# A change to a kernel

A Trainium2 kernel in Tile. Each change is traced through the code before it is run; then its result is given, and at the end why.

## The inputs

From the reference program:

~~~python
D_MODEL = 2048
BATCH = 1
SEQ = 512
DEPTH = 1
SWA_Q_HEADS = 32
SWA_KV_HEADS = 4
SWA_HEAD_DIM = 64
SWA_WINDOW = 128
SWA_BLOCK = 128
ROPE_THETA = 500000.0
ROPE_DIM = SWA_HEAD_DIM // 4
DN_K_HEADS = 16
DN_V_HEADS = 32
DN_HEAD_K = 128
DN_HEAD_V = 128
DN_CONV = 4
DN_CHUNK = 64
EPS = 1e-6
SWA_Q = SWA_Q_HEADS * SWA_HEAD_DIM
SWA_KV = SWA_KV_HEADS * SWA_HEAD_DIM
DN_KEY = DN_K_HEADS * DN_HEAD_K
DN_VAL = DN_V_HEADS * DN_HEAD_V
DN_CONV_CH = 2 * DN_KEY + DN_VAL
IN_SIZES = (SWA_Q, SWA_KV, SWA_KV, SWA_Q, DN_CONV_CH, DN_VAL, DN_V_HEADS, DN_V_HEADS, D_MODEL, D_MODEL)
IN_WIDTH = sum(IN_SIZES)
kernel_name = "hybrid_swa_sink_gated_deltanet_adaln"
_drawn_inputs = setup_inputs
def setup_inputs(seed: int = 0) -> dict:
    key = jax.random.key(seed)
    ks = jax.random.split(key, 20)
    D = D_MODEL
    nrm = jax.random.normal
    x = nrm(ks[0], (BATCH, SEQ, D), jnp.float32)
    c = nrm(ks[1], (BATCH, D), jnp.float32)
    offs = jax.random.randint(ks[2], (BATCH, 1), 0, 4096, dtype=jnp.int32)
    positions = (jnp.arange(SEQ, dtype=jnp.int32)[None, :] + offs).astype(jnp.int32)
    w_ada = nrm(ks[3], (DEPTH, D, 3 * D), jnp.float32) * (0.5 * D ** -0.5)
    b_ada = nrm(ks[4], (DEPTH, 3 * D), jnp.float32) * 0.01
    norm_w = 1.0 + 0.02 * nrm(ks[5], (DEPTH, D), jnp.float32)
    w_in = nrm(ks[6], (DEPTH, D, IN_WIDTH), jnp.float32) * (D ** -0.5)
    q_norm_w = 1.0 + 0.02 * nrm(ks[7], (DEPTH, SWA_HEAD_DIM), jnp.float32)
    k_norm_w = 1.0 + 0.02 * nrm(ks[8], (DEPTH, SWA_HEAD_DIM), jnp.float32)
    sinks = nrm(ks[9], (DEPTH, SWA_Q_HEADS), jnp.float32)
    conv_w = nrm(ks[10], (DEPTH, DN_CONV, DN_CONV_CH), jnp.float32) * 0.5
    a_log = jnp.log(jax.random.uniform(ks[11], (DEPTH, DN_V_HEADS), jnp.float32, 1.0, 16.0))
    dt = jnp.exp(jax.random.uniform(ks[12], (DEPTH, DN_V_HEADS), jnp.float32,
                                    float(np.log(1e-3)), float(np.log(1e-1))))
    dt_bias = dt + jnp.log(-jnp.expm1(-dt))
    dn_norm_w = 1.0 + 0.02 * nrm(ks[13], (DEPTH, DN_HEAD_V), jnp.float32)
    w_o_swa = nrm(ks[14], (DEPTH, SWA_Q, D), jnp.float32) * (SWA_Q ** -0.5)
    w_o_dn = nrm(ks[15], (DEPTH, DN_VAL, D), jnp.float32) * (DN_VAL ** -0.5)
    w_out = nrm(ks[16], (DEPTH, D, D), jnp.float32) * (D ** -0.5)
    return {"x": x, "c": c, "positions": positions, "w_ada": w_ada, "b_ada": b_ada,
            "norm_w": norm_w, "w_in": w_in, "q_norm_w": q_norm_w, "k_norm_w": k_norm_w,
            "sinks": sinks, "conv_w": conv_w, "a_log": a_log, "dt_bias": dt_bias,
            "dn_norm_w": dn_norm_w, "w_o_swa": w_o_swa, "w_o_dn": w_o_dn, "w_out": w_out}
def setup_inputs(seed=0):
    import zlib
    import numpy as np
    out = dict(_drawn_inputs(seed))
    spreads = {}
    factors = {'b_ada': 8.0,
     'norm_w': 8.0,
     'q_norm_w': 8.0,
     'k_norm_w': 8.0,
     'sinks': 8.0,
     'a_log': 2.78,
     'dn_norm_w': 8.0}
    for name, (base, spread) in spreads.items():
        noise = np.random.default_rng([zlib.crc32(name.encode()), seed]).standard_normal(out[name].shape)
        drawn = base * np.exp(spread * noise) if base else spread * noise
        out[name] = __import__('jax').numpy.asarray(drawn.astype(out[name].dtype))
    for name, factor in factors.items():
        out[name] = (out[name] * factor).astype(out[name].dtype)
    return out
~~~

## The kernel

This version passes the check below. Parts that the changes do not touch are left out, as marked.

~~~python
import math
from contextlib import ExitStack
import concourse.bass as bass
import concourse.tile as tile
from concourse import mybir
F32 = mybir.dt.float32
F32R = mybir.dt.float32r
I32 = mybir.dt.int32
AF = mybir.ActivationFunctionType
ALU = mybir.AluOpType
AX = mybir.AxisListType
PSUM = bass.MemoryType.PSUM
DRAM = bass.MemoryType.DRAM
P = 128
# ... lines 15 to 17 left out
NTB = T // P
# ... lines 19 to 22 left out
HD = 64
# ... lines 24 to 40 left out
class Layer:
# ... lines 42 to 51 left out
    def split(self, hi, lo, src):
        h = self.nc.scalar.copy(out=hi, in_=src)
        l = self.nc.vector.tensor_tensor(out=lo, in0=src, in1=hi.bitcast(F32), op=ALU.subtract)
        return h, l
    def rsqrt(self, pool, x, n, tag, bufs=None, share=None):
        nc = self.nc
        yi = pool.tile([P, n], I32, tag=share or tag + "y", name=tag + "y", bufs=bufs)
        t = pool.tile([P, n], F32, tag=share or tag + "t", name=tag + "t", bufs=bufs)
        nc.vector.tensor_scalar(out=yi, in0=x.bitcast(I32), scalar1=-0.5, scalar2=MAGIC, op0=ALU.mult, op1=ALU.add)
# ... lines 61 to 74 left out
    def pump(self):
# ... lines 76 to 85 left out
        for q in list(self.side.values()):
            if not q:
                continue
# ... lines 89 to 173 left out
    def load_job(self):
        j = self.job_load
        if j < len(self.jobs):
# ... lines 177 to 180 left out
            if self.od0 <= j < self.od1:
                own = (j - self.od0) % 3 < 2
            else:
                own = j < self.out0 or (j - self.out0) % 5 < 2
            pool, tag = (self.wraw, "raw") if own else (self.oraw, "rawo")
# ... lines 186 to 223 left out
        nc.tensor.matmul(ps, lhsT=wh, rhs=xh, start=first, stop=False)
        nc.tensor.matmul(ps, lhsT=wh, rhs=xl, start=False, stop=False)
        self.last_mm = nc.tensor.matmul(ps, lhsT=wl, rhs=xh, start=False, stop=last)
    def behind(self, ins, other=None):
        self.tc.add_manual_dep(
            ins.ins, (other or self.last_mm).ins.name, mybir.DependencyInfo(mybir.DependencyClass.NoSync, mybir.DependencyReason.DATA),
# ... lines 230 to 235 left out
    def channel_tile(self, name, xh=None, xl=None):
        xh, xl = (self.hh, self.hl) if xh is None else (xh, xl)
        ps = self.product_bank("mm")
        for kt in range(KT):
            if kt % 8 == 0:
                hi, lo = self.half(name)
            s = slice((kt % 8) * P, (kt % 8) * P + P)
# ... lines 243 to 249 left out
        ps = self.channel_tile(f"{name}{j}")
        th = self.gwk.tile([P, T], F32, tag=self.gtag, name="mth", bufs=9 if self.gtag == "w" else None)
        self.nc.scalar.activation(th, ps, AF.Tanh, scale=0.5)
# ... lines 253 to 259 left out
    def build(self):
        tc, nc, a = self.tc, self.nc, self.a
        with ExitStack() as es:
# ... lines 263 to 265 left out
            self.dnc = self.dnc_es.enter_context(tc.tile_pool(name="dnc", bufs=1, side="right"))
# ... lines 267 to 283 left out
            self.psc = self.psc_es.enter_context(tc.tile_pool(name="psc", bufs=4, space=PSUM, reuse_waits="tile"))
# ... lines 285 to 327 left out
    def startup(self, st):
# ... lines 329 to 368 left out
        nc.vector.tensor_copy(out=scr, in_=self.sc.unsqueeze(2).to_broadcast([P, KT, 32]))
# ... lines 370 to 380 left out
        def ada_sums(kt):
            t = acc[kt] = s2.tile([P, 2], F32, tag="acc", name="acc")
            for j in range(2 if kt == 0 else by_pe(kt)):
# ... lines 384 to 392 left out
                nc.scalar.copy(out=sb, in_=ada[:, o : o + P])
# ... lines 394 to 401 left out
        def adaln(kt):
# ... lines 403 to 412 left out
            made["h"] = nc.scalar.copy(out=self.hh[:, kt, :], in_=h32)
            return h32
        def low(kt, h32):
            ins = made["l"] = nc.vector.tensor_tensor(
                out=self.hl[:, kt, :], in0=h32, in1=self.hh[:, kt, :].bitcast(F32), op=ALU.subtract
# ... lines 418 to 428 left out
        for b2 in (0, 2):
# ... lines 430 to 432 left out
            for b in (b2, b2 + 1):
                xt, u = xts[b], b % 2
                nc.vector.tensor_scalar(out=xt, in0=xt, scalar1=r[:, u : u + 1], scalar2=None, op0=ALU.mult)
                for q in range(4):
# ... lines 437 to 441 left out
                    if q % 2 == 0 or b < 2:
                        self.behind(nc.scalar.copy(out=dst, in_=ps), square)
# ... lines 444 to 448 left out
        def products(kt, parts):
            f, l = kt == 0, kt == KT - 1
            wh, wl = parts
# ... lines 452 to 476 left out
        for i in range(2):
            vt = s2.tile([P, T], F32, tag="h32", name="vt")
            nc.scalar.copy(out=vt, in_=acc_v[i])
# ... lines 480 to 482 left out
    def gates(self, sp):
        nc, a, dnc = self.nc, self.a, self.dnc
        pt = self.ptp
        bd = sp.tile([P, NTB, 2 * VH], F32, name="bd")
        S = [P, NTB, VH]
# ... lines 488 to 494 left out
        pb = pt.tile([P, NTB, 2 * VH], F32, tag="tp", name="pb")
# ... lines 496 to 504 left out
        nc.vector.tensor_tensor(out=y, in0=bd[:, :, VH : 2 * VH], in1=dtb.unsqueeze(1).to_broadcast(S), op=ALU.add)
# ... lines 506 to 513 left out
        nc.vector.scalar_tensor_tensor(out=d, in0=w, scalar=-1.0, in1=u, op0=ALU.add, op1=ALU.subtract)
        nc.vector.reciprocal(out=w, in_=w)
        nc.vector.tensor_tensor(out=d, in0=d, in1=w, op=ALU.mult)
        nc.vector.tensor_tensor(out=lw, in0=lw, in1=d, op=ALU.subtract)
        nc.vector.scalar_tensor_tensor(out=y, in0=y, scalar=0.0, in1=lw, op0=ALU.max, op1=ALU.add)
        nc.vector.scalar_tensor_tensor(
            out=y, in0=y, scalar=-1.0, in1=al.unsqueeze(1).to_broadcast(S), op0=ALU.mult, op1=ALU.mult
# ... lines 521 to 523 left out
        pg = pt.tile([P, 4, P], F32, tag="tp", name="pg")
# ... lines 525 to 530 left out
        self.kd = dnc.tile(S, F32, name="kd")
        nc.scalar.activation(fl(self.kd), pg[:, 2, :], AF.Exp)
# ... lines 533 to 543 left out
        for src, dst in ((G, self.g_rows), (EG, self.eg_rows), (beta, self.b_rows)):
            yield 1
            pr = pt.tile([VH, T], F32, tag="tp", name="pr")
# ... lines 547 to 556 left out
        nc.scalar.activation(y, ps, AF.Copy, scale=w[:, 3:4])
# ... lines 558 to 567 left out
    def delta_keys(self):
# ... lines 569 to 577 left out
        with ExitStack() as sa:
            self.ptp = sa.enter_context(tc.tile_pool(name="ptp", bufs=2, space=PSUM, reuse_waits="tile"))
# ... lines 580 to 601 left out
    def delta_heads(self):
        tc, nc = self.tc, self.nc
        with ExitStack() as sb:
            self.ptp = sb.enter_context(tc.tile_pool(name="ptph", bufs=3, space=PSUM, reuse_waits="tile"))
            self.psc = sb.enter_context(tc.tile_pool(name="psch", bufs=3, space=PSUM, reuse_waits="tile"))
# ... lines 607 to 631 left out
    def keys(self, wk, g, ps):
# ... lines 633 to 636 left out
        pt = self.ptp.tile([P, T], F32, tag="tp", name="ptk")
        self.transpose4(pt, lambda c: y[:, c * P : (c + 1) * P])
        ss = self.sumsq(wk, pt)
# ... lines 640 to 645 left out
        for c in range(NTB):
            nc.scalar.activation(k[:, c, :], pt[:, c * P : (c + 1) * P], AF.Copy, scale=rk[:, c : c + 1])
# ... lines 648 to 650 left out
        pt = self.ptp.tile([P, T], F32, tag="tp", name="ptkT")
        self.transpose4(pt, lambda c: k[:, c, :])
        nc.sync.dma_start(out=self.k_d[g], in_=k.rearrange("p c d -> p (c d)"))
        kT = wk.tile([P, T], F32, tag="kT", name="kT")
        nc.scalar.copy(out=kT, in_=pt)
# ... lines 656 to 659 left out
        for c in range(NTB):
            sl = slice(c * P, (c + 1) * P)
# ... lines 662 to 666 left out
        for e in range(2):
            h = 2 * g + e
            b, hl = h // 16, h % 16
            for k2 in range(2):
                s = slice(k2 * HD, (k2 + 1) * HD)
# ... lines 672 to 674 left out
    def sumsq(self, wk, pt):
        ss = wk.tile([P, NTB], F32, tag="ss", name="ss")
        for c in range(NTB):
            junk = wk.tile([P, P], F32, tag="junk", name="junk", bufs=1)
            self.nc.scalar.activation(junk, pt[:, c * P : (c + 1) * P], AF.Square, accum_out=ss[:, c : c + 1])
# ... lines 680 to 691 left out
    def solve(self, wk, b, eng):
# ... lines 693 to 697 left out
        for k2 in range(2):
            s = slice(k2 * HD, (k2 + 1) * HD)
# ... lines 700 to 709 left out
        self.behind(eng.tensor_tensor(out=A, in0=A, in1=nb.unsqueeze(1).to_broadcast([P, HD, HD]), op=ALU.mult))
        eng.memset(A.rearrange("u j i -> u (j i)")[:, 0 : HD * HD : HD + 1], 1.0)
        for m in range(1, HD - 1):
# ... lines 713 to 716 left out
            self.behind(
                eng.tensor_tensor(
                    out=t,
                    in0=A[:, m : m + 1, m + 1 :].to_broadcast([P, m, n]),
                    in1=A[:, :m, m : m + 1].to_broadcast([P, m, n]),
# ... lines 722 to 727 left out
        for q in range(8):
# ... lines 729 to 731 left out
            self.behind(nc.scalar.copy(out=t, in_=A[:HD, :, q * 8 : (q + 1) * 8].rearrange("u j i -> u i j")))
# ... lines 733 to 737 left out
        self.behind(eng.tensor_tensor(out=A, in0=A, in1=bet.unsqueeze(2).to_broadcast([P, HD, HD]), op=ALU.mult))
        for k2 in range(2):
            s = slice(k2 * HD, (k2 + 1) * HD)
# ... lines 741 to 753 left out
        nc.scalar.activation(zh, ps, AF.Copy, scale=self.dnwh)
        th = wk.tile([P, T], F32, tag="th", name="zth")
        nc.scalar.activation(th, ps, AF.Tanh, scale=0.5)
# ... lines 757 to 759 left out
    def values(self, wk, g, e, ps, st):
# ... lines 761 to 764 left out
        pt = self.ptp.tile([P, T], F32, tag="tp", name="ptv")
        self.transpose4(pt, lambda c: y[:, c * P : (c + 1) * P])
        vt = wk.tile([P, NTB, P], F32, tag="vt", name="vt", bufs=3)
        nc.scalar.copy(out=vt.rearrange("p c d -> p (c d)"), in_=pt)
        st[f"v{e}"] = vt
    def queries(self, wk, g, ps, st):
        nc = self.nc
        sl = lambda c: slice(c * P, (c + 1) * P)
# ... lines 773 to 778 left out
        pt = self.ptp.tile([P, T], F32, tag="tp", name="ptq")
        self.transpose4(pt, lambda c: q[:, sl(c)])
        ss = self.sumsq(wk, pt)
# ... lines 782 to 792 left out
        for e in range(2):
# ... lines 794 to 799 left out
            for k2 in range(2):
                s = slice(k2 * HD, (k2 + 1) * HD)
                nc.sync.dma_start(out=t[s, :, s], in_=self.ts_d[b, k2, hl].rearrange("c j i -> j c i"))
            s = slice(e * HD, (e + 1) * HD)
# ... lines 804 to 824 left out
        py = self.ptp.tile([P, NTB, HD], F32, tag="tp", name="py")
        own = [slice(0, HD), slice(HD, P)]
        for c in range(NTB):
            for e in range(2):
                nc.tensor.matmul(py[own[1 - e], c, :], lhsT=lab[own[e], c, :], rhs=ta[own[e], c, :], start=True, stop=True)
# ... lines 830 to 836 left out
        for e in range(2):
            nc.vector.tensor_tensor(
                out=TT[e][0:HD, :, HD:P],
                in0=pu[e][0:HD],
                in1=self.neg_beta[0:HD, :, 2 * g + e].unsqueeze(2).to_broadcast([HD, NTB, HD]),
# ... lines 842 to 848 left out
    def scan(self, wk, g, k, kT, TT, qd, M, epsq, st):
        nc = self.nc
        sl = lambda c: slice(c * P, (c + 1) * P)
# ... lines 852 to 854 left out
        S = None
        for c in range(NTB):
            if c:
                pp = self.psc.tile([P, 4, P], F32, tag="sc", name="pp")[:, 0:2, :]
                nc.tensor.matmul(pp, lhsT=kT[:, sl(c)], rhs=S, start=True, stop=True)
                r = wk.tile([P, 2, P], F32, tag="r", name="r", bufs=1)
                for e in range(2):
                    nc.vector.scalar_tensor_tensor(
                        out=r[:, e, :], in0=pp[:, e, :], scalar=self.neg_eg[:, c, 2 * g + e : 2 * g + e + 1],
# ... lines 864 to 870 left out
            nc.scalar.copy(out=vn, in_=pv)
            yield 1
            if c < NTB - 1:
                vs = wk.tile([P, 2, P], F32, tag="vs", name="vs", bufs=1)
                for e in range(2):
                    nc.vector.tensor_scalar(
                        out=vs[:, e, :], in0=vn[:, e, :], scalar1=self.kd[:, c, 2 * g + e : 2 * g + e + 1],
# ... lines 878 to 881 left out
            po, pd = pod[:, 0:2, :], pod[:, 2:4, :]
            if c < NTB - 1:
                nc.tensor.matmul(pd, lhsT=k[:, c, :], rhs=vs, start=True, stop=True)
            for e in range(2):
                if c:
                    nc.tensor.matmul(po[:, e, :], lhsT=qd[e][:, c, :], rhs=S[:, e, :], start=True, stop=False)
                nc.tensor.matmul(po[:, e, :], lhsT=M[e][:, c, :], rhs=vn[:, e, :], start=c == 0, stop=True)
            nc.scalar.copy(out=osb[:, :, c, :], in_=po)
            for e in range(2):
                junk = wk.tile([P, P], F32, tag="junk", name="junk", bufs=1)
                nc.scalar.activation(junk, po[:, e, :], AF.Square, accum_out=osq[:, e, c : c + 1])
            if c < NTB - 1:
# ... lines 894 to 902 left out
                S = Sn
# ... lines 904 to 915 left out
        for e in range(2):
            of = osb[:, e]
            nc.vector.tensor_tensor(
                out=of, in0=of, in1=ro[:, e * NTB : (e + 1) * NTB].unsqueeze(2).to_broadcast([P, NTB, P]), op=ALU.mult
            )
        yield 3
        for e in range(2):
            pt = self.ptp.tile([P, T], F32, tag="tp", name="pto")
            self.transpose4(pt, lambda c: osb[:, e, c, :])
            nc.vector.tensor_tensor(out=z[e], in0=pt, in1=z[e], op=ALU.mult)
# ... lines 926 to 929 left out
    def branch_b(self, wk):
# ... lines 931 to 934 left out
        with ExitStack() as es:
# ... lines 936 to 956 left out
            ps, keep = {}, {}
            items = [(h, n, m) for h in range(2) for n in range(2) for m in range(7)]
            for h, n, m in items:
# ... lines 960 to 978 left out
                for p in range(4):
                    hi, lo = self.half(f"od{h}{n}_{m}_{p // 2}")
                    for t in range(2):
                        for k in range(2):
                            kt, cols, tsl = 2 * p + k, slice(k * T, k * T + T), slice(t * P, (t + 1) * P)
# ... lines 984 to 987 left out
                self.go(self.delta_evict(w, pf, h, n, name, dict(ps), keep), 1)
            self.drain_slow(ao)
    def delta_forms(self, wk, w, h, direct, pause):
        nc = self.nc
        lo, hi = slice(0, 256), slice(256, 512)
# ... lines 993 to 1000 left out
        for kt in range(8):
# ... lines 1002 to 1012 left out
            nc.vector.tensor_tensor(out=r0[:, hi], in0=r0[:, hi], in1=r1[:, hi], op=ALU.subtract)
# ... lines 1014 to 1017 left out
            nc.vector.scalar_tensor_tensor(
                out=r0[:, lo], in0=r0[:, hi], scalar=-1.0, in1=r0[:, lo], op0=ALU.mult, op1=ALU.subtract
            )
            put(kt, "s2", r0[:, lo])
            nc.vector.scalar_tensor_tensor(
                out=r1[:, lo], in0=r0[:, lo], scalar=-1.0, in1=r1[:, lo], op0=ALU.mult, op1=ALU.subtract
# ... lines 1024 to 1031 left out
    def form_load(self, h, f, slot):
# ... lines 1033 to 1039 left out
        for i in range(2):
            yield 2 if i else 7
            k = slice(4 * i, 4 * i + 4)
            self.split(hi[:, k, :], lo[:, k, :], lo[:, k, :].bitcast(F32))
    def delta_evict(self, w, pf, h, n, name, ps, keep):
# ... lines 1045 to 1048 left out
        if name in ("m1", "m5"):
            for t in range(2):
                keep[name, t] = w(name)
                nc.scalar.copy(out=keep[name, t], in_=b[t])
# ... lines 1053 to 1056 left out
        k1, k5 = ([keep.get((x, t)) for t in range(2)] for x in ("m1", "m5"))
        for t in range(2):
# ... lines 1059 to 1070 left out
            elif name == "m4":
                TT(out=k1[t], in0=b[t], in1=k1[t], op=ALU.subtract)
                out.append((0, 2 + t, k1[t]))
            else:
                STT(out=k5[t], in0=b[t], scalar=-1.0, in1=k5[t], op0=ALU.mult, op1=ALU.subtract)
                out.append((1, t, k5[t]))
            yield 1
        for c, t, src in out:
            cc = 2 * c + n
            if h == 0:
                yield 1
                self.behind(nc.sync.dma_start(out=self.yo_d[cc, t], in_=src))
                continue
            prev, th = w("prev"), w("th")
            nc.sync.dma_start(out=prev, in_=self.yo_d[cc, t])
            tsl = slice(t * P, (t + 1) * P)
# ... lines 1087 to 1091 left out
            pt = pf.tile([P, 4, P], F32, tag="tp", name="pty", bufs=2)
            self.transpose4(pt.rearrange("p j t -> p (j t)"), lambda j: src[:, j * P : (j + 1) * P])
            STT(out=th, in0=th, scalar=1.0, in1=pt, op0=ALU.add, op1=ALU.mult)
# ... lines 1095 to 1103 left out
    def weight_sums(self, wk):
        nc, a = self.nc, self.a
        sets = [(a["w_od"][0], self.g_d[0]), (a["w_od"][1], self.g_d[1]), (a["w_out"], self.f_d)]
        for w, dst in sets:
            for n in range(2):
                for i in range(2):
                    for h in range(2):
                        cols = slice(h * 1024, (h + 1) * 1024)
# ... lines 1112 to 1116 left out
                            yield 1.0
                        yield 8.0
                        for f, (x, y) in enumerate(((0, 1), (1, 2), (0, 2), (2, 3))):
                            self.behind(nc.vector.tensor_tensor(out=q[f], in0=q[x], in1=q[y], op=ALU.add))
                            yield 6.0
                            self.behind(nc.sync.dma_start(out=dst[n, f, i][:, cols], in_=q[f]))
                        yield 7.0
    def rope_tables(self, wk, keep):
        nc, a = self.nc, self.a
        posi = wk.tile([P, T], I32, tag="r0", name="posi", bufs=1)
        nc.sync.dma_start(out=posi, in_=a["positions"].partition_broadcast(P))
        fr = keep.tile([P, 1], F32, name="freq")
        nc.sync.dma_start(out=fr, in_=a["k_freq"])
        ang = wk.tile([P, T], F32, tag="r1", name="ang", bufs=1)
        nc.vector.tensor_copy(out=ang, in_=posi)
        nc.vector.tensor_scalar(out=ang, in0=ang, scalar1=fr, scalar2=None, op0=ALU.mult)
        n = wk.tile([P, T], F32, tag="r2", name="turns", bufs=1)
        ni = wk.tile([P, T], I32, tag="r0", name="turni", bufs=1)
        nc.vector.tensor_scalar(out=n, in0=ang, scalar1=1.0 / (2 * math.pi), scalar2=None, op0=ALU.mult)
        nc.vector.tensor_copy(out=ni, in_=n)
        nc.vector.tensor_copy(out=n, in_=ni)
        for part in (TWO_PI_HI, TWO_PI_MID, TWO_PI_LO):
            nc.vector.scalar_tensor_tensor(out=ang, in0=n, scalar=-part, in1=ang, op0=ALU.mult, op1=ALU.add)
        def wrap(t):
            for lim, cmp, by in ((math.pi, ALU.is_gt, -2 * math.pi), (-math.pi, ALU.is_lt, 2 * math.pi)):
                nc.vector.tensor_scalar(out=n, in0=t, scalar1=lim, scalar2=by, op0=cmp, op1=ALU.mult)
                nc.vector.tensor_tensor(out=t, in0=t, in1=n, op=ALU.add)
            nc.vector.tensor_scalar(out=t, in0=t, scalar1=3.1415925, scalar2=-3.1415925, op0=ALU.min, op1=ALU.max)
        wrap(ang)
        self.sin = keep.tile([P, T], F32, name="sin")
        self.cos = keep.tile([P, T], F32, name="cos")
        nc.scalar.activation(self.sin, ang, AF.Sin)
        sg = keep.tile([P, 1], F32, name="sgn")
        nc.sync.dma_start(out=sg, in_=a["k_sgn"])
        nc.vector.tensor_scalar(out=self.sin, in0=self.sin, scalar1=sg, scalar2=None, op0=ALU.mult)
        nc.vector.tensor_scalar(out=ang, in0=ang, scalar1=math.pi / 2, scalar2=None, op0=ALU.add)
        wrap(ang)
        nc.scalar.activation(self.cos, ang, AF.Sin)
    def rope(self, x, i):
        nc = self.nc
        t = self.partner[i % 2]
        for b in (0, HD):
            nc.sync.dma_start(out=t[b : b + 8], in_=x[b + 8 : b + 16])
            nc.sync.dma_start(out=t[b + 8 : b + 16], in_=x[b : b + 8])
        yield 1
        nc.gpsimd.tensor_tensor(out=x, in0=x, in1=self.cos, op=ALU.mult)
        yield 2
        nc.vector.tensor_tensor(out=t, in0=t, in1=self.sin, op=ALU.mult)
        nc.vector.tensor_tensor(out=x, in0=x, in1=t, op=ALU.add)
    def attention(self):
        tc, nc, a = self.tc, self.nc, self.a
        with ExitStack() as es:
            self.ptp = es.enter_context(tc.tile_pool(name="ptpa", bufs=2, space=PSUM, reuse_waits="tile"))
            self.psS = es.enter_context(tc.tile_pool(name="pS", bufs=3, space=PSUM, reuse_waits="tile"))
            self.gwk = es.enter_context(tc.tile_pool(name="gwka", bufs=1, reuse_waits="tile"))
            self.psO = es.enter_context(tc.tile_pool(name="pO", bufs=1, space=PSUM, reuse_waits="tile"))
            keep = es.enter_context(tc.tile_pool(name="akeep", bufs=1, reuse_waits="tile"))
            self.vtok_a = keep.tile([P, NTB, 256], F32, name="vtok_a")
            for i in range(2):
                t = keep.tile([P, T], F32, name=f"vch{i}")
                nc.sync.dma_start(out=t, in_=self.v_d[i])
                self.go(self.value_tokens(t, i), 6 + 2 * i)
            self.partner = []
            for i in range(2):
                t = keep.tile([P, T], F32, name=f"partner{i}")
                nc.gpsimd.memset(t, 0.0)
                self.partner.append(t)
            blk = keep.tile([P, P], F32, name="blk")
            nc.sync.dma_start(out=blk, in_=a["k_blk"])
            mask = keep.tile([P, P], F32, name="mask")
            nc.sync.dma_start(out=mask, in_=a["k_mask"])
            self.parts = keep.tile([P, 2, P], F32, name="parts")
            nc.sync.dma_start(out=self.parts, in_=a["k_parts"])
            sink = keep.tile([P, QH], F32, name="sink")
            nc.sync.dma_start(out=sink, in_=a["sinks"].partition_broadcast(P))
            qw = keep.tile([P, 1], F32, name="qw")
            nc.sync.dma_start(out=qw, in_=a["qnw"])
            kw = keep.tile([P, 1], F32, name="kw")
            nc.sync.dma_start(out=kw, in_=a["knw"])
            with ExitStack() as er:
                rwk = er.enter_context(tc.tile_pool(name="rwk", bufs=1, reuse_waits="tile"))
                self.rope_tables(rwk, keep)
            kd = [keep.tile([P, T], F32, name=f"kd{i}") for i in range(4)]
            wk = es.enter_context(tc.tile_pool(name="awk", bufs=2, reuse_waits="tile"))
            for t in range(2):
                self.go(self.key_pair(wk, t, self.channel_tile(f"ak{t}"), blk, kw, kd), 0)
            for n in range(4):
                self.group(wk, kd[n], n, blk, mask, sink, qw)
            for j in range(2, 9):
                self.merge_gate("ma", j, self.ma_d)
            self.drain_live()
    def value_tokens(self, t, i):
        pt = self.ptp.tile([P, NTB, P], F32, tag="tp", name="ptva")
        for c in range(NTB):
            self.nc.tensor.transpose(pt[:, c, :], t[:, c * P : (c + 1) * P], self.ident)
        self.nc.vector.tensor_copy(out=self.vtok_a[:, :, i * P : (i + 1) * P], in_=pt)
        yield
    def key_pair(self, rwk, t, ps, blk, kw, kd):
        nc = self.nc
        sq = rwk.tile([P, T], F32, tag="sq", name="ksq", bufs=4)
        nc.scalar.activation(sq, ps, AF.Square)
        k = rwk.tile([P, T], F32, tag="q", name="ak", bufs=8)
        nc.scalar.activation(k, ps, AF.Copy, scale=kw)
        yield 1
        pss = self.ptp.tile([P, T], F32, tag="tp", name="kss")
        nc.tensor.matmul(pss, lhsT=blk, rhs=sq, start=True, stop=True)
        ms = rwk.tile([P, T], F32, tag="pT", name="kms", bufs=4)
        nc.vector.tensor_scalar(out=ms, in0=pss, scalar1=1.0 / HD, scalar2=EPS, op0=ALU.mult, op1=ALU.add)
        rk = self.rsqrt(rwk, ms, T, "ark", 5, "sm")
        nc.vector.tensor_tensor(out=k, in0=k, in1=rk, op=ALU.mult)
        yield 5
        yield from self.rope(k, t)
        yield 2
        for e in range(2):
            for b in range(2):
                nc.sync.dma_start(out=kd[2 * t + e][b * HD : (b + 1) * HD], in_=k[e * HD : (e + 1) * HD])
    def group(self, wk, kd, n, blk, mask, sink, qw):
        nc = self.nc
        qs, sqs = [], []
        for p in range(4):
            ps = self.channel_tile(f"aq{4 * n + p}")
            q = wk.tile([P, T], F32, tag="q", name="aq", bufs=8)
            nc.scalar.activation(q, ps, AF.Copy, scale=qw)
            sq = wk.tile([P, T], F32, tag="sq", name="qsq", bufs=4)
            nc.scalar.activation(sq, ps, AF.Square)
            self.go(self.rope(q, p), 1)
            sqs.append(sq)
            qs.append(q)
        rs = wk.tile([P, NTB * 8], F32, tag="rs", name="rs")
        self.go(self.scales(wk, sqs, blk, rs), 1)
        sg = wk.tile([P, 4, T], F32, tag="sg", name="sg", bufs=2)
        done = []
        self.go(self.attend(wk, kd, n, mask, sink, qs, rs.rearrange("p (t h) -> p t h", h=8), sg, done), 7)
        for p in range(4):
            self.go(self.out_gate(wk, self.channel_tile(f"ag{4 * n + p}"), sg[:, p, :], done), 0)
    def out_gate(self, wk, ps, sg, done):
        nc = self.nc
        th = wk.tile([P, T], F32, tag="th", name="gth", bufs=1)
        nc.scalar.activation(sg, ps, AF.Copy, scale=0.5)
        nc.scalar.activation(th, ps, AF.Tanh, scale=0.5)
        yield 1
        nc.vector.scalar_tensor_tensor(out=sg, in0=th, scalar=1.0, in1=sg, op0=ALU.add, op1=ALU.mult)
        done.append(1)
    def scales(self, wk, sqs, blk, rs):
        nc = self.nc
        pt = self.ptp.tile([P, T], F32, tag="tp", name="qss")
        for c in range(NTB):
            sl = slice(c * P, (c + 1) * P)
            for p in range(4):
                nc.tensor.matmul(pt[32 * p : 32 * p + 32, sl], lhsT=blk[:, 48:80], rhs=sqs[p][:, sl], start=True, stop=True)
        sb = wk.tile([P, T], F32, tag="th", name="ssb", bufs=1)
        nc.vector.tensor_copy(out=sb, in_=pt)
        yield 2
        pt = self.ptp.tile([P, NTB, P], F32, tag="tp", name="pss")
        for c in range(NTB):
            nc.tensor.transpose(pt[:, c, :], sb[:, c * P : (c + 1) * P], self.ident)
        ss = wk.tile([P, NTB, 8], F32, tag="ss", name="ss")
        nc.vector.tensor_scalar(
            out=ss.rearrange("p c (q e) -> p c q e", e=2), in0=pt.rearrange("p c (q r) -> p c q r", r=32)[:, :, :, 0:32:16],
            scalar1=HD * EPS, scalar2=None, op0=ALU.add,
        )
        nc.vector.tensor_copy(out=rs, in_=self.rsqrt(wk, ss.rearrange("p t h -> p (t h)"), NTB * 8, "rq"))
    def attend(self, wk, kd, n, mask, sink, qs, rs, sg, done):
        nc = self.nc
        for i in range(NTB):
            k0 = 0 if i else P
            isl = slice(i * P, (i + 1) * P)
            r = rs[:, i, :]
            mx = wk.tile([P, 8], F32, tag="mx", name="mx")
            sm = {}
            for pp in range(2):
                tl = []
                for e in range(2):
                    ps = self.psS.tile([P, 2, 2 * P], F32, tag="S", name="S")
                    t = wk.tile([P, 4, P], F32, tag="sm", name="sm", bufs=5)[:, 0:2, :]
                    tl.append((ps, t))
# ... lines 1293 to 1303 stand in the diff
                        nc.scalar.copy(out=t, in_=ps[:, :, P:])
                    else:
                        nc.vector.tensor_tensor(out=t, in0=ps[:, :, P:], in1=mask.unsqueeze(1).to_broadcast(wide), op=ALU.add)
                for e, (ps, t) in enumerate(tl):
                    if i:
                        nc.vector.copy_predicated(out=t, mask=mask.bitcast(I32).unsqueeze(1).to_broadcast(wide), data=ps[:, :, :P])
                    c = 4 * pp + e
                    nc.vector.tensor_reduce(out=mx[:, c : c + 3 : 2], in_=t, axis=AX.X, op=ALU.max)
                yield 2
            sk = sink[:, 8 * n : 8 * n + 8]
            nc.vector.tensor_tensor(out=mx, in0=mx, in1=r, op=ALU.mult)
            nc.vector.tensor_tensor(out=mx, in0=mx, in1=sk, op=ALU.max)
            es = wk.tile([P, 8], F32, tag="es", name="es")
            nc.vector.tensor_tensor(out=es, in0=sk, in1=mx, op=ALU.subtract)
            nc.scalar.activation(es, es, AF.Exp)
            nc.vector.tensor_scalar(out=mx, in0=mx, scalar1=-1.0, scalar2=None, op0=ALU.mult)
            den = wk.tile([P, 8], F32, tag="den", name="den")
            yield 1
            for h in range(8):
                t = sm[h]
                nc.scalar.activation(
                    t, t, AF.Exp, scale=r[:, h : h + 1], bias=mx[:, h : h + 1], accum_out=den[:, h : h + 1]
                )
            yield 4
            nc.vector.tensor_tensor(out=den, in0=den, in1=es, op=ALU.add)
            nc.vector.reciprocal(out=den, in_=den)
            for h in range(8):
                t = sm[h]
                nc.vector.tensor_scalar(out=t, in0=t, scalar1=den[:, h : h + 1], scalar2=None, op0=ALU.mult)
            yield 2
            kbs = [0, 1] if i else [1]
            pTs = {}
            for e in range(2):
                pt = self.ptp.tile([P, T], F32, tag="tp", name="pP")
                self.transpose4(pt, lambda p: sm[2 * p + e])
                four = lambda x: x.rearrange("p (h q) -> p h q", q=P)
                for kb in kbs:
                    pT = pTs[e, kb] = wk.tile([P, T], F32, tag="pT", name="pT", bufs=4)
                    if i:
                        part = self.parts[:, kb, :].unsqueeze(1).to_broadcast([P, 4, P])
                        nc.vector.tensor_tensor(out=four(pT), in0=four(pt), in1=part, op=ALU.mult)
                    elif e:
                        nc.scalar.copy(out=pT, in_=pt)
                    else:
# ... lines 1348 to 1361 stand in the diff
        for p in range(4):
            nc.sync.dma_start(out=self.ao_d[4 * n + p], in_=sg[:, p, :])
    def finish(self, outer, wk, pp):
        tc, nc, a = self.tc, self.nc, self.a
        w = lambda name: wk.tile([P, T], F32, tag="w", name=name, bufs=9)
        with ExitStack() as es:
            yp = es.enter_context(tc.tile_pool(name="fy", bufs=1, side="right", reuse_waits="tile"))
            quad = lambda pool, name: tuple(pool.tile([P, 8, 256], F32R, name=name + x) for x in "hl")
            A = {n: quad(yp, n) for n in ("a11", "s3", "a12", "s1", "s2")}
            yp.tile([P, 504], F32, name="aligny")
            self.c_d = self.dram.tile([8, P, 4, 256], F32, name="c_d")
            lo, hi = slice(0, 256), slice(256, 512)
            with pp:
                for j in range(KT):
                    ps = self.channel_tile(f"os{j}")
                    if j == 0:
                        self.drain_live()
                    m = w("m")
                    nc.sync.dma_start(out=m, in_=self.ma_d[j])
                    yb = w("yb")
                    nc.sync.dma_start(out=yb, in_=self.yb_d[j])
                    if j >= 8:
                        q = w("yq")
                        nc.sync.dma_start(out=q, in_=self.y_d[j - 8])
                    nc.vector.scalar_tensor_tensor(out=m, in0=m, scalar=1.0, in1=ps, op0=ALU.add, op1=ALU.mult)
                    nc.vector.tensor_tensor(out=m, in0=m, in1=yb, op=ALU.add)
                    put = lambda n, src: self.split(A[n][0][:, j % 8, :], A[n][1][:, j % 8, :], src)
                    put("a11" if j < 8 else "a12", m[:, lo])
                    if j < 8:
                        nc.sync.dma_start(out=self.y_d[j], in_=m)
                        nc.vector.tensor_tensor(out=yb[:, lo], in0=m[:, lo], in1=m[:, hi], op=ALU.add)
                        put("s3", yb[:, lo])
                    else:
                        nc.vector.tensor_tensor(out=q[:, hi], in0=q[:, hi], in1=m[:, hi], op=ALU.subtract)
                        put("s1", q[:, hi])
                        nc.vector.scalar_tensor_tensor(
                            out=q[:, lo], in0=q[:, hi], scalar=-1.0, in1=q[:, lo], op0=ALU.mult, op1=ALU.subtract
                        )
                        put("s2", q[:, lo])
                        late = wk.tile([P, 4, 256], F32R, tag="late", name="late", bufs=2)
                        self.split(late[:, 0, :], late[:, 1, :], m[:, hi])
                        s4 = wk.tile([P, 256], F32, tag="s3", name="s4", bufs=1)
                        nc.vector.scalar_tensor_tensor(
                            out=s4, in0=q[:, lo], scalar=-1.0, in1=m[:, lo], op0=ALU.mult, op1=ALU.subtract
                        )
                        self.split(late[:, 2, :], late[:, 3, :], s4)
                        nc.sync.dma_start(out=self.c_d[j - 8], in_=late.bitcast(F32))
            self.h_es.close()
            fx = es.enter_context(tc.tile_pool(name="fx", bufs=1, reuse_waits="tile"))
            self.output(es, w, fx, A)
    def output(self, es, w, fx, A):
        tc, nc, a = self.tc, self.nc, self.a
        pf = es.enter_context(tc.tile_pool(name="pfo", bufs=1, space=PSUM, reuse_waits="tile"))
        late = fx.tile([P, 8, 4, 256], F32, name="late")
        for k, s in enumerate(("a22", "s4")):
            A[s] = tuple(late[:, :, 2 * k + x, :].bitcast(F32R) for x in range(2))
        self.oraw = es.enter_context(tc.tile_pool(name="oraw", bufs=3, reuse_waits="tile"))
        for _ in range(3):
            self.load_job()
        TT, STT = nc.vector.tensor_tensor, nc.vector.scalar_tensor_tensor
        items = [(n, m, p) for n in range(2) for m in range(7) for p in range(4)]
        keep, ps, xs, gts = {}, {}, {}, {}
        steps = []
        def finish_columns(n, c, t, src, sign):
            csl = slice(c * 1024 + n * T, c * 1024 + n * T + T)
            STT(out=src, in0=src, scalar=sign, in1=gts[n][:, c, :], op0=ALU.mult, op1=ALU.mult)
            TT(out=src, in0=src, in1=xs.pop((n, c, t)), op=ALU.add)
            nc.sync.dma_start(out=self.out[t * P : (t + 1) * P, csl], in_=src)
        def ahead(n):
            for t in range(2):
                k = keep["m5", t]
                TT(out=k, in0=k, in1=gts[n][:, 1, :], op=ALU.mult)
                yield
                TT(out=k, in0=xs.pop((n, 1, t)), in1=k, op=ALU.subtract)
# ... lines 1436 to 1438 left out
        def load_x(n, name):
            c, t0 = rows(n, name)
            csl = slice(c * 1024 + n * T, c * 1024 + n * T + T)
# ... lines 1442 to 1445 left out
        def evict(n, name):
            for t in range(2):
                b = ps[name, t]
                if name in ("m1", "m5"):
                    k = fx.tile([P, T], F32, tag=f"{name}{t}", name=name, bufs=1)
                    nc.scalar.copy(out=k, in_=b)
                    keep[name, t] = k
                elif name == "m2":
                    c = w("c11")
                    TT(out=c, in0=b, in1=keep["m1", t], op=ALU.add)
                    finish_columns(n, 0, t, c, 1.0)
                elif name == "m6":
                    u1, u5 = keep["m1", t], keep["m5", t]
# ... lines 1459 to 1467 left out
                elif name == "m4":
                    k = keep["m1", t]
                    TT(out=k, in0=b, in1=k, op=ALU.subtract)
                    finish_columns(n, 0, 2 + t, k, 1.0)
                elif name == "m3" and n:
                    k, c = keep["m5", t], w("c12")
                    TT(out=c, in0=b, in1=gts[n][:, 1, :], op=ALU.mult)
                    TT(out=c, in0=k, in1=c, op=ALU.subtract)
                    o = 1024 + n * T
                    nc.sync.dma_start(out=self.out[t * P : (t + 1) * P, o : o + T], in_=c)
                elif name == "m3":
                    k = keep["m5", t]
# ... lines 1480 to 1482 left out
        for i, (n, m, p) in enumerate(items):
# ... lines 1484 to 1505 left out
            for t in range(2):
                tsl = slice(t * P, (t + 1) * P)
                for kk in range(2):
                    kt = 2 * p + kk
                    ws = slice(kk * T, kk * T + T)
# ... lines 1511 to 1523 left out
    def gate(self, wk):
# ... lines 1525 to 1531 left out
            s = self.sc[:, kt : kt + 1]
            if kt == 0:
                nc.vector.tensor_scalar(out=acc, in0=w, scalar1=s, scalar2=None, op0=ALU.mult)
            else:
                nc.vector.scalar_tensor_tensor(out=acc, in0=w, scalar=s, in1=acc, op0=ALU.mult, op1=ALU.add)
            yield
        b = wk.tile([P, D], F32, tag="gw", name="gb", bufs=1)
        nc.sync.dma_start(out=b, in_=a["b_gate"].partition_broadcast(P))
        yield
        for c in range(4):
            sl = slice(c * T, (c + 1) * T)
            ps = self.ptp.tile([P, T], F32, tag="tp", name="pgate")
            nc.tensor.matmul(ps, lhsT=self.ones, rhs=acc[:, sl], start=True, stop=True)
            nc.vector.tensor_tensor(out=acc[:, sl], in0=ps, in1=b[:, sl], op=ALU.add)
            yield
        nc.vector.tensor_scalar(out=acc, in0=acc, scalar1=0.5, scalar2=None, op0=ALU.mult)
        nc.sync.dma_start(out=self.gate_d, in_=acc[0:1, :])
def layout(i):
    import numpy as np
    f = lambda x: np.ascontiguousarray(x)
    w_in, w_ada = i["w_in"][0], i["w_ada"][0]
    o = {}
    o["x"] = f(i["x"][0])
    o["c"] = f(i["c"].reshape(KT, P).T)
    o["c_row"] = f(i["c"].reshape(D))
    ss = w_ada[:, : 2 * D].T.reshape(2, KT, P, D).transpose(1, 0, 2, 3).copy()
    ss[0::2, 0] = ss[0::2, 0].reshape(-1, P, KT, P).transpose(0, 3, 2, 1).reshape(-1, P, D)
    ss[KT - 1, 0] = ss[KT - 1, 0].reshape(P, KT, P).transpose(2, 1, 0).reshape(P, D)
    ss[0, 1] = ss[0, 1].reshape(P, KT, P).transpose(2, 1, 0).reshape(P, D)
    o["w_ada_ss"] = ss
    o["w_ada_gate"] = f(w_ada.reshape(KT, P, 3, D)[:, :, 2])
    o["b_ada"] = f(i["b_ada"][0].reshape(48, P).T)
    o["b_gate"] = f(i["b_ada"][0].reshape(3, D)[2])
    o["norm_w"] = f(i["norm_w"][0].reshape(KT, P).T)
    st = np.concatenate([w_in[:, 2304:2560], w_in[:, 16896:16960], w_in[:, 6656 : 6656 + NST * P]], 1)
    o["w_st"] = f(st.reshape(KT // 2, 2, P, STW).transpose(0, 2, 1, 3).reshape(KT // 2, P, 2 * STW))
    ch = lambda w: w.reshape(KT, P, -1, P).transpose(2, 1, 0, 3).reshape(-1, P, KT * P)
    o["w_ch"] = f(np.concatenate([ch(w_in[:, 4608:16896]), ch(w_in[:, 19008:]), ch(w_in[:, :2304]), ch(w_in[:, 2560:4608]), ch(w_in[:, 16960:19008])]))
    o["w_os"] = f(ch(i["w_o_swa"][0]))
    quads = lambda w: w.reshape(4, 4, P, 4, 512).transpose(3, 0, 2, 1, 4).reshape(4, 4, P, 2048)
    o["w_od"] = f(np.stack([quads(i["w_o_dn"][0][:D]), quads(i["w_o_dn"][0][D:])]))
    o["w_out"] = f(quads(i["w_out"][0]))
    o["conv_w"] = f(i["conv_w"][0].reshape(4, 64, P).transpose(2, 1, 0))
    o["a_log"] = f(i["a_log"].reshape(VH))
    o["dt_bias"] = f(i["dt_bias"].reshape(VH))
    o["sinks"] = f(i["sinks"].reshape(QH))
    o["qnw"] = f(np.tile(i["q_norm_w"].reshape(HD), 2).reshape(P, 1))
    o["knw"] = f(np.tile(i["k_norm_w"].reshape(HD), 2).reshape(P, 1))
    o["dn_norm_w"] = f(i["dn_norm_w"].reshape(P, 1))
    o["positions"] = f(i["positions"].reshape(T))
    n = np.arange(P)
    o["k_ident"] = np.eye(P, dtype=np.float32)
    le = (n[:, None] <= n[None, :]).astype(np.float32)
    top = (n < HD)[:, None]
    mid = np.where(top, -(1 - le), le) * (top == (n < HD)[None, :])
    o["k_sums"] = f(np.stack([mid, le, 1 - le, np.ones((P, P))], 1).astype(np.float32))
    half = 8
    inv = (500000.0 ** (-np.arange(half, dtype=np.float32) * np.float32(2.0 / 16))).astype(np.float32)
    fr = np.zeros((P, 1), np.float32)
    for b in (0, HD):
        fr[b : b + 8, 0] = inv
        fr[b + 8 : b + 16, 0] = inv
    o["k_freq"] = fr
    sgn = np.ones((P, 1), np.float32)
    for b in (0, HD):
        sgn[b : b + 8] = -1.0
    o["k_sgn"] = sgn
    blk = (n[:, None] // HD == n[None, :] // HD).astype(np.float32)
    o["k_blk"] = blk
    o["k_mask"] = np.where(n[None, :] <= n[:, None], np.float32(0.0), np.float32(NEG))
    o["k_parts"] = f(np.stack([n[:, None] > n[None, :], n[:, None] <= n[None, :]], 1).astype(np.float32))
    return o
_INS = [
    "x", "c", "positions", "w_ada", "b_ada", "norm_w", "w_in", "q_norm_w", "k_norm_w", "sinks", "conv_w", "a_log",
    "dt_bias", "dn_norm_w", "w_o_swa", "w_o_dn", "w_out",
]
def kernel(**inputs):
    import numpy as _np
    import concourse.bacc as _bacc
    from concourse.bass_utils import run_bass_kernel_spmd as _run
    nc = _bacc.Bacc("TRN2", target_bir_lowering=False, num_devices=1, dynamic_dma_scratch_size=1024)
    arrays = {f"in_{n}": v for n, v in layout({n: _np.asarray(inputs[n]) for n in _INS}).items()}
    aps = {
        n[3:]: nc.dram_tensor(n, v.shape, mybir.dt.from_np(v.dtype), kind="ExternalInput").ap() for n, v in arrays.items()
    }
    out = nc.dram_tensor("out_0", (T, D), F32, kind="ExternalOutput").ap()
    with tile.TileContext(nc) as tc:
        Layer(tc, aps, out).build()
    r = _run(nc, [arrays], core_ids=[0])
    return r.results[0]["out_0"].reshape(1, T, D)
~~~

## The check

Each version is built for the chip and then run in the instruction-level simulator with its race detector on. The run must end, and the outputs must be finite and agree with the reference within bounds. A version can fail by a data race, a semaphore race, a deadlock, NaN or inf, wrong values, a read of memory that it has not written, or a refusal by the build. The simulator fills memory that was never written with NaN and refuses most reads of bytes that still belong to an earlier tile. Tile gives a tile its slot at its first write; tiles of one tag take their slots in the order in which the code first writes them, while other ready work may be reordered; a deadlock over slots is found when the kernel is built. The race detector takes semaphore waits and drains, with what follows from them, as order. Queue order serves between TensorE's matmuls and transposes, except in the row-tile case below; on another engine it does not order a compute instruction's write after an earlier compute instruction's read, whatever the distance. It also counts as data races, when nothing orders them, two engines on one PSUM bank and 32-partition quadrant, reads included; two matmuls from different row tiles of one tiling mode into one bank and quadrant; and two Pool instructions in which different Q7 cores both read or both write the same 16 partitions, the cores being counted from each operand's start partition. A wait on an engine's compute instruction covers its earlier compute instructions. Most reads of SBUF or PSUM bytes last written under another tensor's name are refused, padding included.

## Change 1, to the kernel above

~~~diff
--- before.py
+++ after.py
@@ -1293,11 +1293,18 @@
                 for j in range(2):
                     for e, (ps, t) in enumerate(tl):
                         b = slice(e * HD, (e + 1) * HD)
-                        nc.tensor.matmul(
-                            ps[:, j, k0:], lhsT=qs[2 * pp + j][b, isl], rhs=kd[b, (i - 1) * P + k0 : (i + 1) * P],
-                            start=True, stop=True,
-                        )
+                        q = qs[2 * pp + j]
                         sm[2 * (2 * pp + j) + e] = t[:, j, :]
+                        if i == 0:
+                            nc.tensor.matmul(ps[:, j, P:], lhsT=q[b, isl], rhs=kd[b, 0:P], start=True, stop=True)
+                            continue
+                        for u in range(2):
+                            rr = slice(u * HD, (u + 1) * HD)
+                            o = u * HD
+                            nc.tensor.matmul(
+                                ps[rr, j, o : o + 192], lhsT=q[b, i * P + o : i * P + o + HD],
+                                rhs=kd[b, (i - 1) * P + o : (i - 1) * P + o + 192], start=True, stop=True,
+                            )
                 wide = [P, 2, P]
                 for e, (ps, t) in enumerate(tl):
                     if i:
@@ -1348,14 +1355,13 @@
                         nc.vector.tensor_copy(out=pT, in_=pt)
             yield 3 if i else 2
             po = self.psO.tile([P, 4, P], F32, tag="O", name="O")
-            for p in range(4):
-                for kb in kbs:
-                    for e in range(2):
-                        nc.tensor.matmul(
-                            po[e * HD : (e + 1) * HD, p, :],
-                            lhsT=self.vtok_a[:, i - 1 + kb, n * HD : (n + 1) * HD], rhs=pTs[e, kb][:, p * P : (p + 1) * P],
-                            start=kb == kbs[0], stop=kb == kbs[-1],
-                        )
+            for kb in kbs:
+                for e in range(2):
+                    nc.tensor.matmul(
+                        po[e * HD : (e + 1) * HD].rearrange("d p q -> d (p q)"),
+                        lhsT=self.vtok_a[:, i - 1 + kb, n * HD : (n + 1) * HD], rhs=pTs[e, kb],
+                        start=kb == kbs[0], stop=kb == kbs[-1],
+                    )
             while len(done) < 4:
                 yield 1
             nc.vector.tensor_tensor(out=sg[:, :, isl], in0=po, in1=sg[:, :, isl], op=ALU.mult)
~~~

### Trace

1. The diff, hunk by hunk.
- Hunk 1 (scores): for `i == 0` one matmul into `ps[:, j, P:]` from `kd[b, 0:P]`. For `i > 0` the single matmul of 256 columns becomes two: `u = 0` writes `ps[0:64, j, 0:192]`, `u = 1` writes `ps[64:128, j, 64:256]`. Touches pool `psS`, tag "S", shape `[P, 2, 256]` fp32 = 2 KiB, one bank, bufs 3. The readers are unchanged.
- Hunk 2 (P·V): the `p` loop goes; one matmul per `(kb, e)` writes `po[e*64:(e+1)*64]` as 512 columns, `rhs=pTs[e, kb]` whole. Touches pool `psO`, tag "O", one bank, bufs 1.

2. Trip `i = 0`. Before, `k0 = P`: output `ps[:, j, 128:]`, keys `kd[b, -128+128 : 128]` = `kd[b, 0:128]`. The new line has the same output, `lhsT` and `rhs`. `sm[...]` is still assigned, since that line stands above the `continue`. The reader for `i = 0` is `in0=ps[:, :, P:]`, fully written on 128 partitions.

3. Indices for `i > 0`.
- `i = 1, u = 0`: `lhsT = q[b, 128:192]`, `rhs = kd[b, 0:192]`, output columns 0..191.
- `i = 1, u = 1`: `lhsT = q[b, 192:256]`, `rhs = kd[b, 64:256]`, output columns 64..255.
- `i = 2, u = 1`: `rhs = kd[b, 192:384]`.
- `i = 3, u = 1`: `lhsT = q[b, 448:512]`, `rhs = kd[b, 320:512]`, ending at T = 512.
Output column c always holds key `(i-1)*128 + c`, as before. Nothing runs out of bounds; operands are SBUF in, PSUM fp32 out, N = 192 ≤ 512.

4. Can the new score matmuls collide? Row tile follows `b` (partitions 0 or 64), and each `e` has its own `ps` tile, hence its own bank. Both `u` of one tile share the row tile and write quadrants 0-1 and 2-3. Each is `start=True, stop=True`; the `j = 1` start clears written-bits over the bank, not data, as the Trainium skill page "PSUM — Partial Sum Buffer" states, and nothing accumulates here. No two row tiles meet in one live tile.

5. Which columns are left unwritten for `i > 0`? Per `j`: partitions 0..63, columns 192..255, and partitions 64..127, columns 0..63. In bytes of the partition row: for partitions 0..63, 768..1023 (`j = 0`) and 1792..2047 (`j = 1`); for partitions 64..127, 0..255 and 1024..1279.

6. Does the mathematics need those corners? `k_mask` is 0.0 where key column ≤ query row and NEG above. `copy_predicated` takes `ps[:, :, :P]` (previous block) where the mask bits are non-zero, so where column > row; elsewhere `t` keeps the current block. For rows 0..63 the current block is kept at columns ≤ 63, i.e. `ps` columns 128..191: written. For rows 64..127 the previous block is taken at columns > row ≥ 64: written. The selected values are therefore all computed, and `t` would end with correct contents.

7. Do the instructions read the corners anyway? For `i > 0` the first reader is `nc.scalar.copy(out=t, in_=ps[:, :, P:])`: 128 partitions, columns 128..255 of both `j`. On partitions 0..63 this covers columns 192..255, which no instruction writes under this tile. The second reader, `data=ps[:, :, :P]`, covers partitions 64..127, columns 0..63, also unwritten under this tile. The access patterns were not narrowed by the diff, and no memset of `ps` was added.

8. Whose bytes are those? Tiles of tag "S" are first written in code order, three slots. Group `n = 0`, `i = 0` makes four tiles (#0 to #3: `pp` 0 and 1, `e` 0 and 1), using all three slots, each written at columns 128..255 on all partitions. Tile #4 (`i = 1, pp = 0, e = 0`) must take one of these three slots. Its corner at partitions 0..63, columns 192..255 holds the scores that an `i = 0` tile wrote there. The ScalarE copy of tile #4 thus reads bytes last written for an earlier tile. Which slot is handed out does not matter, since every slot has that history.

9. Does the shared name "S" excuse the read? All tiles are made with `name="S"`, but each `tile()` call is a tile of its own, and the check refuses most reads of bytes that still belong to an earlier tile. The other corner is worse: partitions 64..127, columns 0..63 are never written by any "S" tile of `attend`, at `i = 0` or later. They hold data of an earlier PSUM pool (`psc`, `ptp` and others took banks before `attention`) under another tensor's name, or nothing. `copy_predicated` names them in its `data` operand; whether the simulator counts masked-off elements as read, the Trainium skill does not say. The ScalarE copy has no predicate and comes first, so the finding rests on it: a refused read at `n = 0, i = 1, pp = 0, e = 0`.

10. Could the same read be reported as a race instead? The earlier tile's matmul is ordered before that tile's readers, its slot release follows those readers, tile #4's matmuls wait on the release, and the copy waits on those matmuls. The chain of waits orders the old write before the new read, leaving a stale read rather than an unordered one.

11. Hunk 2, shape. The output `po[e*64:(e+1)*64]` flattened is 4 × 128 = 512 fp32, exactly one bank per partition. `lhsT` is `[128, 64]`, `rhs` is `[128, 512]`, at the moving limit. `pT` is laid out `(h q)` with `h = p` by `transpose4(pt, lambda p: sm[2 * p + e])`, matching `(p q)` of `po`.

12. Hunk 2, accumulation. Order for `i > 0`: (kb 0, e 0, start), (kb 0, e 1, start), (kb 1, e 0), (kb 1, e 1). Does the second start wipe the first group's bits? The same PSUM page gives the cleared region as bank × quadrants written: `e = 0` covers quadrants 0-1, `e = 1` quadrants 2-3, so the groups are independent and kb 1 accumulates. For `i = 0`, `kbs = [1]`, start and stop coincide. All use K = 128, a single row tile.

13. Slots in hunk 2. All four `pT` tiles (bufs 4) were already needed together by the first `p` trip; `po` is fully written on both halves before `in0=po` reads it. No wait is lost and no pool grows.

14. Weighing. The build should accept both hunks, and hunk 2 is sound. Hunk 1 keeps every selected value right but leaves two corners of each `i > 0` score tile unwritten while the readers still span them. The first such read, `nc.scalar.copy(out=t, in_=ps[:, :, P:])` at `i = 1`, occurs on every schedule and meets an earlier tile's bytes. The forecast is a refused read of stale memory, ahead of any NaN or value fault.

Verdict before the run: it reads memory that it has not written, or goes out of bounds (chance of passing: 7 in 100).

### Result

The version read memory that it had not written, or went out of bounds.

~~~text
RuntimeError: Attempt to read data for psum tensor S_5488 (id: 140) accessed memory that's potentially conflicting with
  - S_5185 (line 1290, 
~~~

## Trying a fix

Steps 7 and 8 found it: `S_5488` is the tile being read, `S_5185` the earlier tile made at line 1290. The cut message names no reader. The repair can confine the copy and `copy_predicated` to written quarters; a memset would only fill unneeded ones.

~~~diff
--- before.py
+++ after.py
@@ -1309,10 +1309,17 @@
                 for e, (ps, t) in enumerate(tl):
                     if i:
-                        nc.scalar.copy(out=t, in_=ps[:, :, P:])
+                        nc.scalar.copy(out=t[:HD, :, HD:], in_=ps[:HD, :, HD:P])
+                        nc.scalar.copy(out=t[HD:, :, HD:], in_=ps[HD:, :, P + HD :])
+                        nc.scalar.copy(out=t[:, :, :HD], in_=ps[:, :, P : P + HD])
                     else:
                         nc.vector.tensor_tensor(out=t, in0=ps[:, :, P:], in1=mask.unsqueeze(1).to_broadcast(wide), op=ALU.add)
                 for e, (ps, t) in enumerate(tl):
                     if i:
-                        nc.vector.copy_predicated(out=t, mask=mask.bitcast(I32).unsqueeze(1).to_broadcast(wide), data=ps[:, :, :P])
+                        for u in range(2):
+                            rr = slice(u * HD, (u + 1) * HD)
+                            nc.vector.copy_predicated(
+                                out=t[rr, :, rr], mask=mask[rr, rr].bitcast(I32).unsqueeze(1).to_broadcast([HD, 2, HD]),
+                                data=ps[rr, :, rr],
+                            )
                     c = 4 * pp + e
                     nc.vector.tensor_reduce(out=mx[:, c : c + 3 : 2], in_=t, axis=AX.X, op=ALU.max)
~~~

Every `ps` read now lies in columns 0..191 on the lower half and 64..255 on the upper. The three copies fill all of `t`; the two predicated copies touch only its diagonal quarters, where the mask varies. No slot is added. Risks are the narrower mask pattern, ScalarE and VectorE sharing a bank, which Tile should serialise, and a later fault in the merged P·V matmuls. A pass is likely. Chance of passing: 86 in 100.

The patched version passed the check.

The pass confirms that confining both readers' reads of `ps` to written columns removes the refused read. By the code, `tensor_reduce` gets the same values with or without the patch, so the patch only quiets the check and mends no result; the patched version was not run on a chip. Both hunks of the change stay. The price is two more ScalarE copies and one more `copy_predicated` per score tile at `i > 0`. The forecast's "Every `ps` read" holds for `i > 0` only: at `i == 0`, `in0=ps[:, :, P:]` still reads columns 128..255 on all partitions, all written. The run did not test the merged P·V matmuls alone.

## Why change 1 failed

The check's rule decides: most reads of bytes that still belong to an earlier tile are refused, this ScalarE copy's included, whatever later becomes of the value. Before the change, `ps[:, j, k0:]` with `k0 = 0` wrote all 256 columns on all 128 partitions, so it covered both readers.

By the code only the checker objects: `copy_predicated` overwrites the stale corner of `t` before `tensor_reduce`, and the mask never selects the other corner (not run on a chip).

The trace in hindsight. Step 7 decided it, finding that `in_=ps[:, :, P:]` spans columns 192..255 on partitions 0..63; step 8 traced those bytes to an `i = 0` tile.

The result settles step 9's first doubt: tiles sharing the name "S" count as separate owners. It fits step 10: a stale read, not a race. Whether masked-off `data` elements count as read stays open, since the patched version narrows that operand too. The patched version passed with hunk 2 unchanged, which agrees with steps 11 to 13 but tests none of them alone; step 11 also rests on the left-out body of `transpose4`.

To carry over. When the writes to a tile are narrowed, as here a matmul's output that skips masked corners of a PSUM tile, list the written partition × column ranges and compare them with each reader's full access pattern, including values that are overwritten later.
